# A change to a kernel

A Trainium2 kernel in raw Bass. Each change is traced through the code before it is run; then its result is given, and at the end why.

## The inputs

From the reference program:

~~~python
D_MODEL = 1024
BATCH = 1
SEQ = 2048
DEPTH = 1
EPS = 1e-6
HEAD_DIM = 64
LRU_WIDTH = 384
LRU_BLOCKS = 6
LRU_BLOCK = LRU_WIDTH // LRU_BLOCKS
CONV_WIDTH = 4
LRU_C = 8.0
FOX_HEADS = 6
FOX_WIDTH = FOX_HEADS * HEAD_DIM
Q_BLOCK = 128
GLA_HEADS = 4
GLA_DK = 64
GLA_DV = 64
GLA_KW = GLA_HEADS * GLA_DK
GLA_VW = GLA_HEADS * GLA_DV
GLA_RANK = 16
GLA_TAU = 16.0
GLA_CHUNK = 64
D_MIX = LRU_WIDTH + FOX_WIDTH + GLA_VW
SPLIT_SIZES = (LRU_WIDTH, LRU_WIDTH, FOX_WIDTH, FOX_WIDTH, FOX_WIDTH, FOX_HEADS,
               GLA_KW, GLA_KW, GLA_VW, GLA_RANK, GLA_VW)
D_IN = sum(SPLIT_SIZES)
D_FF = -(-8 * D_MODEL // (3 * 256)) * 256
N_MOD = 6
kernel_name = 'hybrid_rglru_fox_gla_block'
_drawn_inputs = setup_inputs
def setup_inputs(seed: int = 0) -> dict:
    key = jax.random.key(seed)
    ks = jax.random.split(key, 24)
    f32 = jnp.float32
    L = DEPTH
    def nrm(k, shape, fan_in, mult=1.0):
        return (jax.random.normal(k, shape, f32) * (mult * fan_in ** -0.5)).astype(f32)
    def gain(k, shape):
        return 1.0 + 0.02 * jax.random.normal(k, shape, f32)
    def small(k, shape):
        return 0.01 * jax.random.normal(k, shape, f32)
    a0 = jax.random.uniform(ks[12], (L, LRU_WIDTH), f32, minval=0.9, maxval=0.999)
    return {
        'x': jax.random.normal(ks[0], (BATCH, SEQ, D_MODEL), f32),
        'c': jax.random.normal(ks[1], (BATCH, D_MODEL), f32),
        'norm1_gain': gain(ks[2], (L, D_MODEL)),
        'norm2_gain': gain(ks[3], (L, D_MODEL)),
        'w_mod': nrm(ks[4], (L, D_MODEL, N_MOD * D_MODEL), D_MODEL, 0.5),
        'b_mod': small(ks[5], (L, N_MOD * D_MODEL)),
        'w_in': nrm(ks[6], (L, D_MODEL, D_IN), D_MODEL),
        'conv_w': nrm(ks[7], (L, CONV_WIDTH, LRU_WIDTH), CONV_WIDTH),
        'conv_b': small(ks[8], (L, LRU_WIDTH)),
        'lru_w_r': nrm(ks[9], (L, LRU_BLOCKS, LRU_BLOCK, LRU_BLOCK), LRU_BLOCK),
        'lru_b_r': small(ks[10], (L, LRU_WIDTH)),
        'lru_w_i': nrm(ks[11], (L, LRU_BLOCKS, LRU_BLOCK, LRU_BLOCK), LRU_BLOCK),
        'lru_b_i': small(ks[13], (L, LRU_WIDTH)),
        'lru_lambda': jnp.log(a0) - jnp.log1p(-a0),
        'fox_b_f': jax.random.uniform(ks[14], (L, FOX_HEADS), f32, minval=1.0, maxval=4.0),
        'fox_q_gain': gain(ks[15], (L, HEAD_DIM)),
        'fox_k_gain': gain(ks[16], (L, HEAD_DIM)),
        'gla_w_alpha': nrm(ks[17], (L, GLA_RANK, GLA_KW), GLA_RANK),
        'gla_b_alpha': small(ks[18], (L, GLA_KW)),
        'gla_out_gain': gain(ks[19], (L, GLA_DV)),
        'w_out': nrm(ks[20], (L, D_MIX, D_MODEL), D_MIX),
        'ffn_w_gate_up': nrm(ks[21], (L, D_MODEL, 2 * D_FF), D_MODEL),
        'ffn_w_down': nrm(ks[22], (L, D_FF, D_MODEL), D_FF),
    }
def setup_inputs(seed=0):
    import zlib
    import numpy as np
    out = dict(_drawn_inputs(seed))
    spreads = {}
    factors = {'norm1_gain': 8.0,
     'norm2_gain': 30.571,
     'b_mod': 4.809,
     'conv_b': 47.222,
     'lru_b_r': 58.62,
     'lru_b_i': 54.409,
     'fox_q_gain': 53.002,
     'fox_k_gain': 42.829,
     'gla_w_alpha': 2.673,
     'gla_b_alpha': 64.0,
     'gla_out_gain': 23.784,
     'fox_b_f': 3.896}
    for name, (base, spread) in spreads.items():
        noise = np.random.default_rng([zlib.crc32(name.encode()), seed]).standard_normal(out[name].shape)
        drawn = base * np.exp(spread * noise) if base else spread * noise
        out[name] = __import__('jax').numpy.asarray(drawn.astype(out[name].dtype))
    for name, factor in factors.items():
        out[name] = (out[name] * factor).astype(out[name].dtype)
    return out
~~~

## The kernel

This version passes the check below. Parts that the changes do not touch are left out, as marked.

~~~python
from contextlib import ExitStack
import numpy as np
import concourse.bass as bass
from concourse import mybir
F32 = mybir.dt.float32
F32R = mybir.dt.float32r
U32 = mybir.dt.uint32
ALU = mybir.AluOpType
ACT = mybir.ActivationFunctionType
AX = mybir.AxisListType
P = 128
D_MODEL = 1024
SEQ = 2048
EPS = 1e-6
HEAD_DIM = 64
LRU_WIDTH = 384
CONV_WIDTH = 4
LRU_C = 8.0
FOX_HEADS = 6
# ... lines 20 to 26 left out
BLK = 512
NBLK = SEQ // BLK
LRU_T = LRU_WIDTH // P
FOX_T = FOX_HEADS * HEAD_DIM // P
GLA_T = GLA_HEADS * HEAD_DIM // P
T_XA, T_YA = 0, LRU_T
T_FQ = T_YA + LRU_T
T_FK, T_FV = T_FQ + FOX_T, T_FQ + 2 * FOX_T
T_GQ = T_FV + FOX_T
T_GK, T_GV, T_GG = T_GQ + GLA_T, T_GQ + 2 * GLA_T, T_GQ + 3 * GLA_T
T_MISC = T_GG + GLA_T
N_PROJ = T_MISC + 1
# ... lines 39 to 50 stand in the diff
                  ("conv_b", LRU_T), ("b_r", LRU_T), ("b_i", LRU_T), ("lam", LRU_T), ("q_gain", 1),
                  ("k_gain", 1), ("b_alpha", GLA_T), ("out_gain", 1), ("b_f", 1)):
    VEC[_name] = _at
# ... lines 54 to 62 left out
def project_in(nc, vec, mod, xT, w_mod, w_in, consts, vec_in, proj):
    with ExitStack() as ctx:
        sb = lambda n, s, d=F32: ctx.enter_context(nc.sbuf_tensor(n, s, d))
        ps = lambda n, s, d=F32: ctx.enter_context(nc.psum_tensor(n, s, d))
        sem = lambda n: ctx.enter_context(nc.semaphore(n))
        two = lambda n: [sem(n + "_even"), sem(n + "_odd")]
# ... lines 69 to 97 left out
        tile_done, staged, stored = sem("tile_done"), sem("staged"), two("stored")
        with nc.Block() as block:
            @block.sync
            def _(sp):
# ... lines 102 to 117 left out
            def _(pool):
# ... lines 119 to 129 left out
            def _(act):
# ... lines 131 to 134 left out
                for n in range(NBLK):
# ... lines 136 to 144 left out
                    for k in range(KD):
                        last = nc.scalar.activation(h_hi[:, k, n * BLK:(n + 1) * BLK], x_kt[:, n % 2, k], ACT.Identity,
                                                    bias=mod[:, SHIFT1 + k:SHIFT1 + k + 1], scale=scale_a[:, k:k + 1])
# ... lines 148 to 166 left out
            def _(dve):
# ... lines 168 to 183 left out
                for n in range(NBLK):
                    xb, cols = x_kt[:, n % 2], slice(n * BLK, (n + 1) * BLK)
# ... lines 186 to 232 left out
def recurrent_branch(nc, vec, w_gates, proj, mix):
    with ExitStack() as ctx:
        sb = lambda n, s, d=F32: ctx.enter_context(nc.sbuf_tensor(n, s, d))
        ps = lambda n, s, d=F32: ctx.enter_context(nc.psum_tensor(n, s, d))
        sem = lambda n: ctx.enter_context(nc.semaphore(n))
# ... lines 238 to 250 left out
        conv_ready, gates_done, act_done, out_ready, stored = sem("lru_conv_ready"), sem("lru_gates_done"), sem("lru_act_done"), sem("lru_out_ready"), sem("lru_stored")
# ... lines 252 to 254 left out
        with nc.Block() as block:
            @block.sync
            def _(sp):
# ... lines 258 to 265 left out
            def _(pool):
# ... lines 267 to 273 left out
            def _(act):
# ... lines 275 to 293 left out
            def _(dve):
# ... lines 295 to 346 left out
            def _(pe):
# ... lines 348 to 356 left out
def fox_operands(nc, vec, consts, fox_rows, proj, q_split, k_split, bias_split, v_nat):
    HEADS2 = 2 * FOX_HEADS
    TILES = 2 * FOX_T
    with ExitStack() as ctx:
        sb = lambda n, s, d=F32: ctx.enter_context(nc.sbuf_tensor(n, s, d))
        ps = lambda n, s, d=F32: ctx.enter_context(nc.psum_tensor(n, s, d))
        sem = lambda n: ctx.enter_context(nc.semaphore(n))
# ... lines 364 to 368 left out
        ident = sb("fp_ident", [P, P])
# ... lines 370 to 374 left out
        bias_hi, bias_lo = (t[FF_ROW:FF_ROW + FOX_HEADS] for t in (hi, lo))
        ones_col = sb("fp_ones_col", [FF_ROW + FOX_HEADS, 1])
        ones_row = ones_col[FF_ROW:FF_ROW + FOX_HEADS].to_broadcast([FOX_HEADS, SEQ])
        gains = sb("fp_gains", [P, 2])
        banks = ps("fp_banks", [P, 8, BLK])
        loaded, v_loaded, squared, summed, mean_out = sem("fp_loaded"), sem("fp_v_loaded"), sem("fp_squared"), sem("fp_summed"), sem("fp_mean_out")
# ... lines 381 to 387 stand in the diff
                sp.dma_start(ident[:], consts[:, C_IDENT * P:(C_IDENT + 1) * P]).then_inc(consts_in, 16)
                sp.dma_start(rows_sel[:], fox_rows[:, 0:TILES * HEADS2].rearrange("p (t h) -> p t h", t=TILES)).then_inc(consts_in, 16)
                sp.dma_start(back_sel[:], fox_rows[0:HEADS2, TILES * HEADS2:].rearrange("h (t p) -> h t p", t=TILES)).then_inc(consts_in, 16)
                sp.dma_start(qk[:], proj[T_FQ:T_FQ + TILES].rearrange("t p n -> p t n")).then_inc(loaded, 16)
                sp.dma_start(v_raw[:], proj[T_FV:T_FV + FOX_T].rearrange("t p n -> p t n")).then_inc(v_loaded, 16)
                for t in range(TILES):
                    split, j = (q_split, k_split)[t // FOX_T], t % FOX_T
                    sp.wait_ge(hi_done, t + 1)
                    for h in range(2):
                        sp.dma_start(split[2 * j + h, 0], hi[HEAD_DIM * h:HEAD_DIM * (h + 1)].bitcast(F32)).then_inc(hi_out, 16)
                    sp.wait_ge(lo_done, t + 1)
                    for h in range(2):
                        sp.dma_start(split[2 * j + h, 1], lo[HEAD_DIM * h:HEAD_DIM * (h + 1)].bitcast(F32)).then_inc(lo_out, 16)
                sp.wait_ge(hi_out, 32 * TILES)
                sp.wait_ge(lo_out, 32 * TILES)
            @block.gpsimd
# ... lines 404 to 409 stand in the diff
                pool.wait_ge(f_out, 48)
                for t in range(TILES):
                    pool.wait_ge(hi_done, t + 1)
                    if t >= 1:
                        pool.wait_ge(lo_out, 32 * t)
                    nc.gpsimd.tensor_tensor(lo[:], qk[:, t], hi[:].bitcast(F32), ALU.subtract).then_inc(lo_done, 1)
            @block.scalar
            def _(act):
# ... lines 418 to 425 left out
                nc.scalar.activation(rstd, rstd, ACT.Exp, scale=-0.5).then_inc(ln_done, 1)
# ... lines 427 to 429 left out
                nc.scalar.activation(e_neg, e_neg, ACT.Exp, scale=-1.0).then_inc(ln_done, 1)
# ... lines 431 to 433 left out
                for t in range(TILES):
                    act.wait_ge(normed, t + 1)
                    if t >= 1:
                        act.wait_ge(lo_done, t)
                        act.wait_ge(hi_out, 32 * t)
                    nc.scalar.activation(hi[:], qk[:, t], ACT.Copy).then_inc(hi_done, 1)
# ... lines 440 to 446 stand in the diff
                nc.vector.tensor_scalar(gains[:, 0:1], vec[:, VEC["q_gain"]:VEC["q_gain"] + 1], HEAD_DIM ** -0.5, None, ALU.mult)
                nc.vector.tensor_copy(gains[:, 1:2], vec[:, VEC["k_gain"]:VEC["k_gain"] + 1])
                dve.wait_ge(f_out, 16)
                nc.vector.tensor_scalar(logit, logit, vec[FF_ROW:FF_ROW + FOX_HEADS, VEC["b_f"]:VEC["b_f"] + 1], None, ALU.add).then_inc(f_link, 1)
                dve.wait_ge(summed, TILES)
                nc.vector.tensor_scalar(mean, banks[0:HEADS2, 0:4].rearrange("p b n -> p (b n)"), EPS, None, ALU.add).then_inc(mean_out, 1)
                dve.wait_ge(ln_done, 2)
                nc.vector.tensor_tensor(newton, rstd, rstd, ALU.mult).then_inc(chain, 1)
                dve.wait_ge(chain, 1)
                nc.vector.tensor_tensor(newton, newton, mean, ALU.mult).then_inc(chain, 1)
                dve.wait_ge(chain, 2)
                nc.vector.tensor_scalar(newton, newton, -0.5, 1.5, ALU.mult, ALU.add).then_inc(chain, 1)
                dve.wait_ge(chain, 3)
                nc.vector.tensor_tensor(rstd, rstd, newton, ALU.mult).then_inc(rstd_done, 1)
                dve.wait_ge(ln_done, 4)
                nc.vector.tensor_scalar(err, e_neg, 1.0, None, ALU.add).then_inc(f_link, 1)
                dve.wait_ge(ln_done, 5)
                nc.vector.reciprocal(recip, err).then_inc(f_link, 1)
                nc.vector.scalar_tensor_tensor(out=err, in0=err, scalar=-1.0, in1=e_neg, op0=ALU.add, op1=ALU.subtract).then_inc(f_link, 1)
                dve.wait_ge(f_link, 4)
                nc.vector.tensor_tensor(err, err, recip, ALU.mult).then_inc(f_link, 1)
                dve.wait_ge(f_link, 5)
                nc.vector.tensor_scalar(recip, logit, 0.0, None, ALU.min).then_inc(f_link, 1)
                nc.vector.tensor_tensor(log1p, log1p, err, ALU.subtract).then_inc(f_link, 1)
                dve.wait_ge(f_link, 7)
                nc.vector.tensor_tensor(err, log1p, recip, ALU.subtract).then_inc(f_link, 1)
                dve.wait_ge(f_link, 8)
                dve.wait_ge(f_act, 1)
                nc.vector.tensor_tensor_scan(log1p, ones_row, err, 0.0, ALU.mult, ALU.add).then_inc(f_link, 1)
# ... lines 476 to 478 left out
                nc.vector.tensor_tensor(bias_lo, log1p, bias_hi.bitcast(F32), ALU.subtract).then_inc(f_hi, 1)
                for t in range(TILES):
                    dve.wait_ge(spread, t + 1)
                    nc.vector.scalar_tensor_tensor(out=qk[:, t], in0=qk[:, t], scalar=gains[:, t // FOX_T:t // FOX_T + 1],
                                                   in1=banks[:, 0:4].rearrange("p b n -> p (b n)"), op0=ALU.mult, op1=ALU.mult).then_inc(normed, 1)
                for n in range(4 * FOX_T):
# ... lines 485 to 493 stand in the diff
                pe.wait_ge(consts_in, 48)
                for t in range(TILES):
                    pe.wait_ge(squared, t + 1)
                    for b in range(NBLK):
# ... lines 498 to 508 left out
                for t in range(TILES):
                    if t >= 1:
                        pe.wait_ge(normed, t)
                    for b in range(NBLK):
                        last = nc.tensor.matmul(banks[:, b], back_sel[:, t], rstd[:, b * BLK:(b + 1) * BLK], start=True, stop=True)
                    last.then_inc(spread, 1)
                for n in range(4, 4 * FOX_T):
# ... lines 516 to 721 stand in the diff
    NG = NBLK
    CPG = BLK // GLA_CHUNK
    with ExitStack() as ctx:
        sb = lambda n, s, d=F32: ctx.enter_context(nc.sbuf_tensor(n, s, d))
        ps = lambda n, s, d=F32: ctx.enter_context(nc.psum_tensor(n, s, d))
        sem = lambda n: ctx.enter_context(nc.semaphore(n))
        gq, gk, gv, gg = (sb("ga_" + n, [P, SEQ]) for n in ("gq", "gk", "gv", "gg"))
        glow, w_a, b_a = sb("ga_glow", [GLA_RANK, SEQ]), sb("ga_w_a", [GLA_RANK, P]), sb("ga_b_a", [P, 1])
        ident, head_ones, mask = sb("ga_ident", [P, P]), sb("ga_head_ones", [P, P]), sb("ga_mask", [P, P])
# ... lines 731 to 744 left out
        turn_ps, o_ps, mean_ps = ps("ga_turn_ps", [P, 2, BLK]), ps("ga_o_ps", [P, BLK]), ps("ga_mean_ps", [P, BLK])
        base, loaded, made, copied, z_done, z_biased = sem("ga_base"), sem("ga_loaded"), sem("ga_made"), sem("ga_copied"), sem("ga_z_done"), sem("ga_z_biased")
        act_step, dve_step, cum_ready, turned, turn_read = sem("ga_act_step"), sem("ga_dve_step"), sem("ga_cum_ready"), sem("ga_turned"), sem("ga_turn_read")
        att_done, att_masked, kv_done, state_done, o_done = sem("ga_att_done"), sem("ga_att_masked"), sem("ga_kv_done"), sem("ga_state_done"), sem("ga_o_done")
        squared, mean_done, norm_act, o_normed, gated, stored = sem("ga_squared"), sem("ga_mean_done"), sem("ga_norm_act"), sem("ga_o_normed"), sem("ga_gated"), sem("ga_stored")
        chunks = lambda t: t.rearrange("p (c n) -> p c n", n=GLA_CHUNK)
        half = lambda h: slice(HEAD_DIM * h, HEAD_DIM * (h + 1))
        with nc.Block() as block:
            @block.sync
            def _(sp):
# ... lines 755 to 767 left out
            def _(pool):
# ... lines 769 to 778 left out
            def _(act):
# ... lines 780 to 808 left out
            def _(dve):
# ... lines 810 to 910 left out
        sb = lambda n, s, d=F32: ctx.enter_context(nc.sbuf_tensor(n, s, d))
        ps = lambda n, s, d=F32: ctx.enter_context(nc.psum_tensor(n, s, d))
        sem = lambda n: ctx.enter_context(nc.semaphore(n))
        two = lambda n: [sem(n + "_even"), sem(n + "_odd")]
# ... lines 915 to 923 left out
        in_consts, made, mix_in, mix_hi, mix_lo = sem("po_in_consts"), sem("po_made"), two("po_mix_in"), sem("po_mix_hi"), sem("po_mix_lo")
        w_in, hi_ready, lo_ready, x_in = two("po_w_in"), sem("po_hi_ready"), sem("po_lo_ready"), two("po_x_in")
        tile_done, x2_ready, stored, squared, added = sem("po_tile_done"), sem("po_x2_ready"), two("po_stored"), sem("po_squared"), sem("po_added")
# ... lines 927 to 1032 left out
def feed_forward(nc, vec, mod, mean_rstd, w_gate_up, w_down, x2, yT):
    UP, DOWN = KF, 2 * KD
    UNITS = UP + DOWN
    HALF = KF // 2
    with ExitStack() as ctx:
        sb = lambda n, s, d=F32: ctx.enter_context(nc.sbuf_tensor(n, s, d))
        ps = lambda n, s, d=F32: ctx.enter_context(nc.psum_tensor(n, s, d))
        sem = lambda n: ctx.enter_context(nc.semaphore(n))
        two = lambda n: [sem(n + "_even"), sem(n + "_odd")]
# ... lines 1042 to 1057 left out
        res_in, y_ready, stored = two("ff_res_in"), sem("ff_y_ready"), two("ff_stored")
        with nc.Block() as block:
# ... lines 1060 to 1149 left out
            def _(dve):
# ... lines 1151 to 1186 left out
            def _(pe):
# ... lines 1188 to 1212 left out
def lay_out(inputs):
    a = {k: np.asarray(v) for k, v in inputs.items()}
    f32 = np.float32
    cols = lambda v, n: v.reshape(n, P).T
# ... lines 1217 to 1232 left out
    parts = {
# ... lines 1234 to 1237 left out
        "b_alpha": cols(a["gla_b_alpha"][0], GLA_T), "out_gain": twice(a["gla_out_gain"][0]), "b_f": b_f,
    }
    gate_up = a["ffn_w_gate_up"][0].reshape(KD, P, 2, KF, P).transpose(3, 1, 2, 0, 4)
    down = a["ffn_w_down"][0].reshape(2, KF // 2, P, KD, P).transpose(3, 0, 2, 1, 4)
    p, q = np.arange(P)[:, None], np.arange(P)[None, :]
    same_head = p // HEAD_DIM == q // HEAD_DIM
# ... lines 1244 to 1249 stand in the diff
    head_of = 2 * np.arange(tiles6)[None, :] + np.arange(P)[:, None] // HEAD_DIM
    one_hot = head_of[:, :, None] == np.arange(2 * FOX_HEADS)
    fox_rows = np.zeros((P, tiles6 * 2 * FOX_HEADS + tiles6 * P), f32)
    fox_rows[:, :tiles6 * 2 * FOX_HEADS] = (one_hot / HEAD_DIM).reshape(P, -1)
    fox_rows[:2 * FOX_HEADS, tiles6 * 2 * FOX_HEADS:] = one_hot.transpose(2, 1, 0).reshape(2 * FOX_HEADS, -1)
# ... lines 1255 to 1267 left out
def build(nc, xT, vec_in, w_mod, w_in, w_gates, w_alpha, w_out, w_gate_up, w_down, consts, fox_rows, yT):
    proj = nc.dram_tensor("proj_dram", [N_PROJ, P, SEQ], F32).ap()
    xT = xT.rearrange("k p n -> p k n")
    with ExitStack() as ctx:
        vec = ctx.enter_context(nc.sbuf_tensor("vec", [P, N_VEC], F32))
        mod = ctx.enter_context(nc.sbuf_tensor("mod", [P, 6 * KD], F32))
        project_in(nc, vec, mod, xT, w_mod, w_in, consts, vec_in, proj)
        mix = nc.dram_tensor("mix_dram", [MIX_T, P, SEQ], F32).ap()
        x2 = nc.dram_tensor("x2_dram", [KD, P, SEQ], F32).ap()
        q_split = nc.dram_tensor("q_split_dram", [FOX_HEADS, 2, HEAD_DIM, SEQ], F32).ap()
# ... lines 1278 to 1284 stand in the diff
        mean_rstd = ctx.enter_context(nc.sbuf_tensor("mean_rstd", [P, SEQ], F32))
        project_out(nc, vec, mod, mean_rstd, xT, w_out, consts, mix, x2)
        feed_forward(nc, vec, mod, mean_rstd, w_gate_up, w_down, x2, yT)
def kernel(**inputs):
# ... lines 1289 to 1292 left out
    args = [nc.dram_tensor(f"in_{name}", a.shape, mybir.dt.from_np(a.dtype), kind="ExternalInput").ap() for name, a in arrays.items()]
    args.append(nc.dram_tensor("out_yT", (KD, P, SEQ), F32, kind="ExternalOutput").ap())
# ... lines 1295 to 1298 left out
~~~

## The check

Each version is built for the chip and then run in the instruction-level simulator with its race detector on. The run must end, and the outputs must be finite and agree with the reference within bounds. A version can fail by a data race, a semaphore race, a deadlock, NaN or inf, wrong values, a read of memory that it has not written, or a refusal by the build. The simulator fills memory that was never written with NaN and refuses most reads of bytes that still belong to an earlier tile.

## Change 1, to the kernel above

~~~diff
--- before.py
+++ after.py
@@ -39,12 +39,7 @@
 FF_ROW = 32
 MIX_T = LRU_T + FOX_T + GLA_T
 MASKED = -1.0e30
-C_MEAN, C_HEAD, C_IDENT, C_CAUSAL, C_CHUNK = range(5)
-N_CONST = 5
-C_MEAN, C_HEAD, C_IDENT, C_CAUSAL, C_CHUNK = range(5)
-N_CONST = 5
-C_MEAN, C_HEAD, C_IDENT, C_CAUSAL, C_CHUNK = range(5)
-N_CONST = 5
+C_MEAN, C_HEAD, C_IDENT, C_CAUSAL, C_CAUSAL_T, C_CHUNK = range(6)
 VEC = {}
 _at = 0
 for _name, _n in (("c", KD), ("g1", KD), ("g2", KD), ("b_mod", 6 * KD), ("conv_w", CONV_WIDTH * LRU_T),
@@ -381,7 +376,7 @@
         ln_done, rstd_done, spread, normed, hi_done, lo_done = sem("fp_ln_done"), sem("fp_rstd_done"), sem("fp_spread"), sem("fp_normed"), sem("fp_hi_done"), sem("fp_lo_done")
         hi_out, lo_out, v_t, v_hi_done, v_lo_done = sem("fp_hi_out"), sem("fp_lo_out"), sem("fp_v_t"), sem("fp_v_hi_done"), sem("fp_v_lo_done")
         f_act, f_link, f_hi, f_out, chain, consts_in = sem("fp_f_act"), sem("fp_f_link"), sem("fp_f_hi"), sem("fp_f_out"), sem("fp_chain"), sem("fp_consts_in")
-        v4 = v_nat[:, :, :, :].rearrange("p h t (w d) -> p h t w d", w=2)
+        v_hi, v_lo = v_nat[:, :, :, 0:HEAD_DIM], v_nat[:, :, :, HEAD_DIM + 2:2 * HEAD_DIM + 2]
         with nc.Block() as block:
             @block.sync
             def _(sp):
@@ -404,6 +399,8 @@
             def _(pool):
                 pool.dma_start(logit, proj[T_MISC, FF_ROW:FF_ROW + FOX_HEADS]).then_inc(f_out, 16)
                 nc.gpsimd.memset(ones_col[:], 1.0).then_inc(f_act, 1)
+                pool.wait_ge(f_act, 1)
+                nc.gpsimd.memset(v_nat[:, :, :, HEAD_DIM:HEAD_DIM + 2].rearrange("p h t d -> p (h t) d").bitcast(F32), 1.0).then_inc(f_act, 1)
                 pool.wait_ge(f_hi, 2)
                 pool.dma_start(bias_split[:, 0], bias_hi.bitcast(F32)).then_inc(f_out, 16)
                 pool.dma_start(bias_split[:, 1], bias_lo.bitcast(F32)).then_inc(f_out, 16)
@@ -440,7 +437,7 @@
                 for n in range(4 * FOX_T):
                     j, g = n // 4, n % 4
                     act.wait_ge(v_t, n + 1)
-                    nc.scalar.activation(v4[:, 2 * j:2 * j + 2, 4 * g:4 * g + 4, 0].rearrange("p h t d -> p t h d"),
+                    nc.scalar.activation(v_hi[:, 2 * j:2 * j + 2, 4 * g:4 * g + 4].rearrange("p h t d -> p t h d"),
                                          banks[:, 4 + n % 4].rearrange("p (t h d) -> p t h d", t=4, h=2), ACT.Copy).then_inc(v_hi_done, 1)
             @block.vector
             def _(dve):
@@ -485,9 +482,9 @@
                     j, g = n // 4, n % 4
                     dve.wait_ge(v_hi_done, n + 1)
                     for h in range(2):
-                        last = nc.vector.tensor_tensor(v4[:, 2 * j + h, 4 * g:4 * g + 4, 1],
+                        last = nc.vector.tensor_tensor(v_lo[:, 2 * j + h, 4 * g:4 * g + 4],
                                                        banks[:, 4 + n % 4].rearrange("p (t h d) -> p t h d", t=4, h=2)[:, :, h],
-                                                       v4[:, 2 * j + h, 4 * g:4 * g + 4, 0].bitcast(F32), ALU.subtract)
+                                                       v_hi[:, 2 * j + h, 4 * g:4 * g + 4].bitcast(F32), ALU.subtract)
                     last.then_inc(v_lo_done, 1)
             @block.tensor
             def _(pe):
@@ -516,206 +513,246 @@
                     pe.wait_ge(v_lo_done, n - 3)
                     transpose_v(n)
 def forgetting_attention(nc, consts, q_split, k_split, bias_split, v_nat, mix):
-    NQ = SEQ // P
-    CH = [(i, c, min(4, i + 1 - 4 * c)) for i in range(NQ) for c in range(i // 4 + 1)]
-    NCH = len(CH)
-    first = {i: min(m for m, x in enumerate(CH) if x[0] == i) for i in range(NQ)}
-    last_of = {i: max(m for m, x in enumerate(CH) if x[0] == i) for i in range(NQ)}
-    def ahead(m, by):
-        i, c, _ = CH[m]
-        if i + by >= NQ:
-            return []
-        mine = list(range(first[i + by], last_of[i + by] + 1))
-        return mine[c:] if m == last_of[i] else mine[c:c + 1]
-    mix_heads = mix[LRU_T:LRU_T + FOX_T].rearrange("t (w d) n -> (t w) d n", w=2)
+    HPB = 2
+    UNITS = [(hh, b) for hh in range(HPB) for b in range(NBLK)]
+    NU = len(UNITS)
+    TPB = BLK // P
+    VW = HEAD_DIM + 2
+    CHUNKS = [(u, i, c, min(BLK, (TPB * b + i + 1) * P - c * BLK)) for u, (hh, b) in enumerate(UNITS) for i in range(TPB) for c in range(b + 1)]
+    ITEMS = [(u, kt, max(0, kt - TPB * b)) for u, (hh, b) in enumerate(UNITS) for kt in range(TPB * (b + 1))]
+    NC, NI = len(CHUNKS), len(ITEMS)
+    chunks_of = lambda u: [n for n, x in enumerate(CHUNKS) if x[0] == u]
+    items_of = lambda u: [m for m, x in enumerate(ITEMS) if x[0] == u]
+    beside = {m: [] for m in range(NI)}
+    for u in range(NU - 1):
+        its, chs = items_of(u), chunks_of(u + 1)
+        per = -(-len(chs) // max(1, len(its) - 2))
+        for n, ch in enumerate(chs):
+            beside[its[n // per]].append(ch)
+    SB, TB = 2, 3
+    on_pool = lambda m: ITEMS[m][1] % 3 == 1
+    pool_count = lambda m: sum(on_pool(x) for x in range(m + 1))
+    dve_count = lambda m: m + 1 - pool_count(m)
+    POOL_ALL, DVE_ALL = pool_count(NI - 1), dve_count(NI - 1)
+    LOOPS = FOX_HEADS // HPB
     with ExitStack() as ctx:
         sb = lambda n, s, d=F32: ctx.enter_context(nc.sbuf_tensor(n, s, d))
         ps = lambda n, s, d=F32: ctx.enter_context(nc.psum_tensor(n, s, d))
         sem = lambda n: ctx.enter_context(nc.semaphore(n))
-        QS = 4
-        k_a = sb("fa_k_a", [P, FOX_HEADS, SEQ], F32R)
-        k_b = sb("fa_k_b", [HEAD_DIM + 2, FOX_HEADS, SEQ], F32R)
-        q_a = sb("fa_q_a", [P, QS, P], F32R)
-        q_b = sb("fa_q_b", [HEAD_DIM + 2, QS, P], F32R)
-        ident = sb("fa_ident", [P, P])
-        ident_r = sb("fa_ident_r", [P, P], F32R)
-        causal_r = sb("fa_causal_r", [P, P], F32R)
-        scores = sb("fa_scores", [P, 2, SEQ])
-        probs = sb("fa_probs", [P, 2, SEQ])
-        p_hi = sb("fa_p_hi", [P, 2, BLK], F32R)
-        p_lo = sb("fa_p_lo", [P, 2, BLK], F32R)
-        ch_max = sb("fa_ch_max", [P, 2, 4])
-        neg_max = sb("fa_neg_max", [P, 2])
-        ch_sum = sb("fa_ch_sum", [P, 4, 4])
-        row_sum, inv_sum = sb("fa_row_sum", [P, 1]), sb("fa_inv_sum", [P, 1])
-        part = sb("fa_part", [P, HEAD_DIM])
-        o_nat = sb("fa_o_nat", [P, 4, P])
-        o_t = sb("fa_o_t", [HEAD_DIM, 2, BLK])
-        s_ps = ps("fa_s_ps", [P, 3, BLK])
-        t_ps = ps("fa_t_ps", [P, 2, BLK])
-        o_ps = ps("fa_o_ps", [P, 2, BLK])
-        ot_ps = ps("fa_ot_ps", [P, BLK])
-        k_in, const_in, made, filled = sem("fa_k_in"), sem("fa_const_in"), sem("fa_made"), sem("fa_filled")
-        q_in = [sem("fa_q_in%d" % s) for s in range(QS)]
-        s_done, max_done, neg_done, exp_done = sem("fa_s_done"), sem("fa_max_done"), sem("fa_neg_done"), sem("fa_exp_done")
-        t_done, hi_done, lo_done, pv_done = sem("fa_t_done"), sem("fa_hi_done"), sem("fa_lo_done"), sem("fa_pv_done")
-        fin_link, fin_done, ot_done, ot_copied = sem("fa_fin_link"), sem("fa_fin_done"), sem("fa_ot_done"), sem("fa_ot_copied")
-        stored = [sem("fa_stored0"), sem("fa_stored1")]
+        two = lambda n: [sem(n + "_even"), sem(n + "_odd")]
+        k_a, q_a = sb("fa_k_a", [P, HPB, SEQ], F32R), sb("fa_q_a", [P, HPB, SEQ], F32R)
+        k_b, q_b = sb("fa_k_b", [HEAD_DIM + 4, HPB, SEQ], F32R), sb("fa_q_b", [HEAD_DIM + 4, HPB, SEQ], F32R)
+        MAXROW = HEAD_DIM + 2
+        ROWS_B = HEAD_DIM + 4
+        ident, ident_r = sb("fa_ident", [P, P]), sb("fa_ident_r", [P, P], F32R)
+        masks, masks_r = sb("fa_masks", [P, 2, P]), sb("fa_masks_r", [P, 2, P], F32R)
+        ch_max = sb("fa_ch_max", [P, 2, TPB, NBLK])
+        neg_max = sb("fa_neg_max", [P, 2, TPB])
+        m_cols = sb("fa_m_cols", [P, 2, TPB, ROWS_B], F32R)
+        probs = sb("fa_probs", [P, TB, BLK])
+        p_hi, p_lo = sb("fa_p_hi", [P, TB, BLK], F32R), sb("fa_p_lo", [P, TB, BLK], F32R)
+        inv_sum = sb("fa_inv_sum", [P, 2, TPB])
+        o_nat = sb("fa_o_nat", [P, NBLK, TPB, P])
+        o_t = sb("fa_o_t", [P, 2, BLK])
+        s_ps, st_ps = ps("fa_s_ps", [P, SB, BLK]), ps("fa_st_ps", [P, TB, BLK])
+        o_ps, ot_ps = ps("fa_o_ps", [P, 2, BLK]), ps("fa_ot_ps", [P, BLK])
+        o4 = lambda u: o_ps[:, u % 2, 0:TPB * VW].rearrange("p (t v) -> p t v", t=TPB)
+        const_in, made, filled = sem("fa_const_in"), sem("fa_made"), sem("fa_filled")
+        qk_in = two("fa_qk_in")
+        m_turned, m_copied = sem("fa_m_turned"), sem("fa_m_copied")
+        s_done, max_done, neg_done, hi_m, m_ready = sem("fa_s_done"), sem("fa_max_done"), sem("fa_neg_done"), sem("fa_hi_m"), sem("fa_m_ready")
+        st_done, exp_done, hi_done, lo_dve, lo_pool, pv_done = sem("fa_st_done"), sem("fa_exp_done"), sem("fa_hi_done"), sem("fa_lo_dve"), sem("fa_lo_pool"), sem("fa_pv_done")
+        inv_done, fin_done, ot_done, ot_copied, stored = sem("fa_inv_done"), sem("fa_fin_done"), sem("fa_ot_done"), sem("fa_ot_copied"), two("fa_stored")
         with nc.Block() as block:
             @block.sync
             def _(sp):
                 sp.dma_start(ident[:], consts[:, C_IDENT * P:(C_IDENT + 1) * P]).then_inc(const_in, 16)
-                sp.dma_start(scores[:, 0, 0:P], consts[:, C_CAUSAL * P:(C_CAUSAL + 1) * P]).then_inc(const_in, 16)
-                for half in range(2):
-                    sp.dma_start(k_a[HEAD_DIM * half:HEAD_DIM * (half + 1)].bitcast(F32), k_split[:, 0].rearrange("h d n -> d h n")).then_inc(k_in, 16)
-                sp.dma_start(k_b[0:HEAD_DIM].bitcast(F32), k_split[:, 1].rearrange("h d n -> d h n")).then_inc(k_in, 16)
-                for w in range(2):
-                    sp.dma_start(k_b[HEAD_DIM + w:HEAD_DIM + w + 1].bitcast(F32), bias_split[:, w].rearrange("(o h) n -> o h n", o=1)).then_inc(k_in, 16)
-                with sp.Fori(0, FOX_HEADS) as h:
-                    for i in range(NQ):
-                        sp.wait_ge(s_done, NCH * h + (last_of[i - QS] + 2 if i >= QS else 1))
-                        cols = slice(i * P, (i + 1) * P)
-                        sp.dma_start(q_a[:, i % QS].bitcast(F32), q_split[bass.ds(h, 1), :, :, cols].rearrange("o w d n -> (o w d) n")).then_inc(q_in[i % QS], 16)
-                        sp.dma_start(q_b[0:HEAD_DIM, i % QS].bitcast(F32), q_split[bass.ds(h, 1), 0, :, cols].rearrange("o d n -> (o d) n")).then_inc(q_in[i % QS], 16)
+                sp.dma_start(masks[:], consts[:, C_CAUSAL * P:(C_CAUSAL + 2) * P].rearrange("p (w n) -> p w n", w=2)).then_inc(const_in, 16)
+                sp.wait_ge(filled, 2)
+                with sp.Fori(0, LOOPS) as j:
+                    for hh in range(HPB):
+                        h = bass.ds(HPB * j + hh, 1)
+                        sp.wait_ge(st_done, NI * j + (items_of(NBLK * hh + NBLK - 1)[-1] + 1))
+                        one = lambda t: t.rearrange("o d n -> (o d) n")
+                        sp.dma_start(q_a[:, hh].bitcast(F32), q_split[h].rearrange("o w d n -> (o w d) n")).then_inc(qk_in[hh], 16)
+                        sp.dma_start(k_a[0:HEAD_DIM, hh].bitcast(F32), one(k_split[h, 0])).then_inc(qk_in[hh], 16)
+                        sp.dma_start(k_a[HEAD_DIM:P, hh].bitcast(F32), one(k_split[h, 0])).then_inc(qk_in[hh], 16)
+                        sp.dma_start(q_b[0:HEAD_DIM, hh].bitcast(F32), one(q_split[h, 0])).then_inc(qk_in[hh], 16)
+                        sp.dma_start(k_b[0:HEAD_DIM, hh].bitcast(F32), one(k_split[h, 1])).then_inc(qk_in[hh], 16)
+                        sp.dma_start(k_b[HEAD_DIM:MAXROW, hh].bitcast(F32), one(bias_split[h])).then_inc(qk_in[hh], 16)
             @block.gpsimd
             def _(pool):
-                nc.gpsimd.memset(o_nat[:], 0.0).then_inc(filled, 1)
+                nc.gpsimd.memset(q_b[HEAD_DIM:].bitcast(F32), 1.0).then_inc(filled, 1)
                 pool.wait_ge(filled, 1)
-                nc.gpsimd.memset(q_b[HEAD_DIM:HEAD_DIM + 2].bitcast(F32), 1.0).then_inc(filled, 1)
+                nc.gpsimd.memset(k_b[HEAD_DIM:].bitcast(F32), 1.0).then_inc(filled, 1)
+                pool.wait_ge(filled, 2)
+                nc.gpsimd.memset(m_cols[:].bitcast(F32), 1.0).then_inc(filled, 1)
+                with pool.Fori(0, LOOPS) as j:
+                    for m, (u, kt, r) in enumerate(ITEMS):
+                        if on_pool(m):
+                            pool.wait_ge(hi_done, NI * j + (m + 1))
+                            nc.gpsimd.tensor_tensor(p_lo[:, m % TB, r * P:BLK], probs[:, m % TB, r * P:BLK], p_hi[:, m % TB, r * P:BLK].bitcast(F32),
+                                                    ALU.subtract).then_inc(lo_pool, 1)
             @block.scalar
             def _(act):
+                act.sem_inc(ot_copied, 1)
+                act.sem_inc(m_copied, 1)
+                act.wait_ge(filled, 1)
                 for s in range(2):
                     act.sem_inc(stored[s], 16)
-                act.sem_inc(exp_done, 1)
-                act.sem_inc(ot_copied, 1)
-                with act.Fori(0, FOX_HEADS) as h:
-                    def exponentials(m):
-                        i, c, w = CH[m]
-                        if c == 0:
-                            act.wait_ge(neg_done, NQ * h + (i + 1))
-                            act.wait_ge(t_done, NCH * h + (last_of[i - 2] + 2 if i >= 2 else 1))
-                            act.wait_ge(fin_done, NQ * h + (i + 1))
-                        cols = slice(c * BLK, c * BLK + w * P)
-                        nc.scalar.activation(probs[:, i % 2, cols], scores[:, i % 2, cols], ACT.Exp, bias=neg_max[:, i % 2:i % 2 + 1],
-                                             accum_out=ch_sum[:, i % 4, c:c + 1]).then_inc(exp_done, 1)
-                    def copy_out(g):
-                        act.wait_ge(ot_done, 4 * h + (g + 1))
-                        act.wait_ge(stored[g % 2], 32 * h + (16 * (g // 2) + 16))
-                        nc.scalar.activation(o_t[:, g % 2], ot_ps[0:HEAD_DIM], ACT.Copy).then_inc(ot_copied, 1)
-                        act.wait_ge(ot_copied, 4 * h + (g + 2))
-                        act.dma_start(mix_heads[bass.ds(h, 1), :, g * BLK:(g + 1) * BLK].rearrange("o d n -> (o d) n"), o_t[:, g % 2]).then_inc(stored[g % 2], 16)
-                    exponentials(0)
-                    for m, (i, c, w) in enumerate(CH):
-                        for n in ahead(m, 1):
-                            exponentials(n)
-                        act.wait_ge(t_done, NCH * h + (m + 2))
-                        act.wait_ge(pv_done, NCH * h + (m + 1))
-                        nc.scalar.activation(p_hi[:, m % 2, 0:w * P], t_ps[:, m % 2, 0:w * P], ACT.Copy).then_inc(hi_done, 1)
-                        if m > 0 and m == last_of[i] and i % 4 == 1 and i > 4:
-                            copy_out(i // 4 - 1)
-                    copy_out(NQ // 4 - 1)
+                with act.Fori(0, LOOPS) as j:
+                    def copy_out(b):
+                        act.wait_ge(ot_done, NBLK * j + (NBLK + b + 1))
+                        act.wait_ge(stored[b % 2], 16 * (NBLK // 2) * j + (16 * (b // 2) + 16))
+                        nc.scalar.activation(o_t[:, b % 2], ot_ps[:], ACT.Copy).then_inc(ot_copied, 1)
+                        act.wait_ge(ot_copied, NBLK * j + (b + 2))
+                        act.dma_start(mix[bass.ds(j + LRU_T, 1), :, b * BLK:(b + 1) * BLK].rearrange("o p n -> (o p) n"), o_t[:, b % 2]).then_inc(stored[b % 2], 16)
+                    def copy_m(u):
+                        hh, b = UNITS[u]
+                        act.wait_ge(m_turned, NU * j + (u + 3))
+                        nc.scalar.activation(q_b[HEAD_DIM:ROWS_B, hh, b * BLK:(b + 1) * BLK], ot_ps[HEAD_DIM:ROWS_B], ACT.Copy).then_inc(m_copied, 1)
+                    copy_m(0)
+                    for m, (u, kt, r) in enumerate(ITEMS):
+                        cols = slice(r * P, BLK)
+                        act.wait_ge(st_done, NI * j + (NI + m + 1))
+                        act.wait_ge(pv_done, NI * j + (m + 1))
+                        nc.scalar.activation(probs[:, m % TB, cols], st_ps[:, m % TB, cols], ACT.Exp).then_inc(exp_done, 1)
+                        nc.scalar.activation(p_hi[:, m % TB, cols], st_ps[:, m % TB, cols], ACT.Exp).then_inc(hi_done, 1)
+                        if u > NBLK and m == items_of(u)[2]:
+                            copy_out(u - NBLK - 1)
+                        if u + 1 < NU and m == items_of(u)[-2]:
+                            copy_m(u + 1)
+                    copy_out(NBLK - 1)
                 for s in range(2):
-                    act.wait_ge(stored[s], 16 + 16 * (NQ // 8) * FOX_HEADS)
+                    act.wait_ge(stored[s], 16 + 16 * (NBLK // 2) * LOOPS)
             @block.vector
             def _(dve):
                 dve.wait_ge(const_in, 32)
                 nc.vector.tensor_copy(ident_r[:], ident[:]).then_inc(made, 1)
-                nc.vector.tensor_copy(causal_r[:], scores[:, 0, 0:P]).then_inc(made, 1)
-                dve.wait_ge(made, 2)
-                dve.wait_ge(filled, 2)
-                dve.sem_inc(max_done, 3)
-                dve.sem_inc(lo_done, 2)
-                dve.sem_inc(fin_done, 4)
-                with dve.Fori(0, FOX_HEADS) as h:
-                    def maxima(m):
-                        i, c, w = CH[m]
-                        if c == 0:
-                            dve.wait_ge(exp_done, NCH * h + (last_of[i - 2] + 2 if i >= 2 else 1))
-                        dve.wait_ge(s_done, NCH * h + (m + 2))
-                        nc.vector.tensor_scalar(scores[:, i % 2, c * BLK:c * BLK + w * P], s_ps[:, m % 3, 0:w * P], 1.0, None, ALU.mult, ALU.max,
-                                                accum_out=ch_max[:, i % 2, c:c + 1]).then_inc(max_done, 1)
-                        if m == last_of[i]:
-                            dve.wait_ge(max_done, NCH * h + (m + 4))
-                            nc.vector.tensor_reduce(neg_max[:, i % 2:i % 2 + 1], ch_max[:, i % 2, 0:c + 1], AX.X, ALU.max, negate=True).then_inc(neg_done, 1)
-                    def finish(i):
-                        n = i // 4 + 1
-                        dve.wait_ge(pv_done, NCH * h + (last_of[i] + 3))
-                        nc.vector.tensor_reduce(row_sum[:], ch_sum[:, i % 4, 0:n], AX.X, ALU.add).then_inc(fin_link, 1)
-                        dve.wait_ge(fin_link, 3 * NQ * h + (3 * i + 1))
-                        nc.vector.reciprocal(inv_sum[:], row_sum[:]).then_inc(fin_link, 1)
-                        dve.wait_ge(fin_link, 3 * NQ * h + (3 * i + 2))
-                        nc.vector.tensor_scalar(part[:], o_ps[:, i % 2, 0:HEAD_DIM], inv_sum[:], None, ALU.mult).then_inc(fin_link, 1)
-                        dve.wait_ge(fin_link, 3 * NQ * h + (3 * i + 3))
-                        nc.vector.scalar_tensor_tensor(out=o_nat[:, i % 4, 0:HEAD_DIM], in0=o_ps[:, i % 2, HEAD_DIM:P], scalar=inv_sum[:], in1=part[:],
-                                                       op0=ALU.mult, op1=ALU.add).then_inc(fin_done, 1)
-                    for i in range(2):
-                        maxima(i)
-                    for m, (i, c, w) in enumerate(CH):
-                        for n in ahead(m, 2):
+                nc.vector.tensor_copy(masks_r[:], masks[:]).then_inc(made, 1)
+                dve.sem_inc(max_done, SB)
+                dve.sem_inc(fin_done, 2)
+                dve.sem_inc(pv_done, TB)
+                dve.sem_inc(ot_done, NBLK)
+                dve.sem_inc(m_turned, 2)
+                dve.wait_ge(filled, 3)
+                with dve.Fori(0, LOOPS) as j:
+                    def maxima(n):
+                        u, i, c, w = CHUNKS[n]
+                        b = UNITS[u][1]
+                        dve.wait_ge(s_done, NC * j + (n + 1))
+                        nc.vector.tensor_reduce(ch_max[:, u % 2, i, c:c + 1], s_ps[:, n % SB, 0:w], AX.X, ALU.max).then_inc(max_done, 1)
+                        if n == chunks_of(u)[-1]:
+                            dve.wait_ge(max_done, NC * j + (n + 1 + SB))
+                            nc.vector.tensor_reduce(neg_max[:, u % 2], ch_max[:, u % 2, :, 0:b + 1], AX.X, ALU.max, negate=True).then_inc(neg_done, 1)
+                            dve.wait_ge(neg_done, NU * j + (u + 1))
+                            dve.wait_ge(m_turned, NU * j + (u + 1))
+                            nc.vector.tensor_copy(m_cols[:, u % 2, :, MAXROW], neg_max[:, u % 2]).then_inc(hi_m, 1)
+                            dve.wait_ge(hi_m, NU * j + (u + 1))
+                            nc.vector.tensor_tensor(m_cols[:, u % 2, :, MAXROW + 1], neg_max[:, u % 2], m_cols[:, u % 2, :, MAXROW].bitcast(F32), ALU.subtract).then_inc(m_ready, 1)
+                    def finish(u):
+                        hh, b = UNITS[u]
+                        dve.wait_ge(pv_done, NI * j + (items_of(u)[-1] + 1 + TB))
+                        nc.vector.reciprocal(inv_sum[:, u % 2], o4(u)[:, :, HEAD_DIM]).then_inc(inv_done, 1)
+                        dve.wait_ge(inv_done, NU * j + (u + 1))
+                        if hh == 0:
+                            dve.wait_ge(ot_done, NBLK * j + (b + 1))
+                        nc.vector.tensor_tensor(o_nat[:, b, :, HEAD_DIM * hh:HEAD_DIM * (hh + 1)], o4(u)[:, :, 0:HEAD_DIM],
+                                                inv_sum[:, u % 2, :, None].to_broadcast([P, TPB, HEAD_DIM]), ALU.mult).then_inc(fin_done, 1)
+                    for n in chunks_of(0):
+                        maxima(n)
+                    for m, (u, kt, r) in enumerate(ITEMS):
+                        for n in beside[m]:
                             maxima(n)
-                        dve.wait_ge(hi_done, NCH * h + (m + 1))
-                        nc.vector.tensor_tensor(p_lo[:, m % 2, 0:w * P], t_ps[:, m % 2, 0:w * P], p_hi[:, m % 2, 0:w * P].bitcast(F32), ALU.subtract).then_inc(lo_done, 1)
-                        if i >= 1 and m == first[i]:
-                            finish(i - 1)
-                    finish(NQ - 1)
+                        if not on_pool(m):
+                            dve.wait_ge(hi_done, NI * j + (m + 1))
+                            nc.vector.tensor_tensor(p_lo[:, m % TB, r * P:BLK], probs[:, m % TB, r * P:BLK], p_hi[:, m % TB, r * P:BLK].bitcast(F32),
+                                                    ALU.subtract).then_inc(lo_dve, 1)
+                        if u >= 1 and m == items_of(u)[1]:
+                            finish(u - 1)
+                    finish(NU - 1)
             @block.tensor
             def _(pe):
                 pe.wait_ge(made, 2)
                 pe.wait_ge(filled, 2)
-                pe.wait_ge(k_in, 80)
-                pe.sem_inc(s_done, 1)
-                pe.sem_inc(t_done, 1)
-                pe.sem_inc(pv_done, 2)
-                with pe.Fori(0, FOX_HEADS) as h:
-                    def score(m):
-                        i, c, w = CH[m]
-                        if c == 0:
-                            pe.wait_ge(q_in[i % QS], 128 * h + 32 * (i // QS + 1))
-                        pe.wait_ge(max_done, NCH * h + (m + 1))
-                        out, cols = s_ps[:, m % 3, 0:w * P], slice(c * BLK, c * BLK + w * P)
-                        diagonal = m == last_of[i]
-                        nc.tensor.matmul(out, q_a[:, i % QS], k_a[:, bass.ds(h, 1), cols].rearrange("p o n -> p (o n)"), start=True, stop=False)
-                        last = nc.tensor.matmul(out, q_b[:, i % QS], k_b[:, bass.ds(h, 1), cols].rearrange("p o n -> p (o n)"), start=False, stop=not diagonal)
+                pe.sem_inc(st_done, NI)
+                with pe.Fori(0, LOOPS) as j:
+                    def score(n):
+                        u, i, c, w = CHUNKS[n]
+                        hh, b = UNITS[u]
+                        if b == 0:
+                            pe.wait_ge(qk_in[hh], 96 * j + 96)
+                        pe.wait_ge(max_done, NC * j + (n + 1))
+                        out, keys = s_ps[:, n % SB, 0:w], slice(c * BLK, c * BLK + w)
+                        qt = slice((TPB * b + i) * P, (TPB * b + i + 1) * P)
+                        diagonal = c == b
+                        nc.tensor.matmul(out, q_a[:, hh, qt], k_a[:, hh, keys], start=True, stop=False)
+                        last = nc.tensor.matmul(out, q_b[0:MAXROW, hh, qt], k_b[0:MAXROW, hh, keys], start=False, stop=not diagonal)
                         if diagonal:
-                            last = nc.tensor.matmul(s_ps[:, m % 3, (w - 1) * P:w * P], ident_r[:], causal_r[:], start=False, stop=True)
+                            last = nc.tensor.matmul(s_ps[:, n % SB, w - P:w], ident_r[:], masks_r[:, 0], start=False, stop=True)
                         last.then_inc(s_done, 1)
+                    def score_t(m):
+                        u, kt, r = ITEMS[m]
+                        hh, b = UNITS[u]
+                        if m == items_of(u)[0]:
+                            pe.wait_ge(m_copied, NU * j + (u + 2))
+                        if m >= TB:
+                            pe.wait_ge(hi_done, NI * j + (m + 1 - TB))
+                        out, kts = st_ps[:, m % TB, r * P:BLK], slice(kt * P, (kt + 1) * P)
+                        qs = slice(b * BLK + r * P, (b + 1) * BLK)
+                        diagonal = kt >= TPB * b
+                        nc.tensor.matmul(out, k_a[:, hh, kts], q_a[:, hh, qs], start=True, stop=False)
+                        last = nc.tensor.matmul(out, k_b[:, hh, kts], q_b[:, hh, qs], start=False, stop=not diagonal)
+                        if diagonal:
+                            last = nc.tensor.matmul(st_ps[:, m % TB, r * P:(r + 1) * P], ident_r[:], masks_r[:, 1], start=False, stop=True)
+                        last.then_inc(st_done, 1)
                     def times_v(m):
-                        i, c, w = CH[m]
-                        if c == 0:
-                            pe.wait_ge(fin_done, NQ * h + (i + 3))
-                        pe.wait_ge(lo_done, NCH * h + (m + 3))
-                        for t in range(w):
-                            kt = 4 * c + t
-                            nc.tensor.matmul(o_ps[:, i % 2, 0:P], p_hi[:, m % 2, t * P:(t + 1) * P], v_nat[:, bass.ds(h, 1), kt].rearrange("p o n -> p (o n)"),
-                                             start=(kt == 0), stop=False)
-                            last = nc.tensor.matmul(o_ps[:, i % 2, 0:HEAD_DIM], p_lo[:, m % 2, t * P:(t + 1) * P],
-                                                    v_nat[:, bass.ds(h, 1), kt, 0:HEAD_DIM].rearrange("p o n -> p (o n)"), start=False, stop=(kt == i))
+                        u, kt, r = ITEMS[m]
+                        hh, b = UNITS[u]
+                        if kt == 0:
+                            pe.wait_ge(fin_done, NU * j + (u + 1))
+                        if on_pool(m):
+                            pe.wait_ge(lo_pool, POOL_ALL * j + pool_count(m))
+                        else:
+                            pe.wait_ge(lo_dve, DVE_ALL * j + dve_count(m))
+                        v_hi = v_nat[:, bass.ds(HPB * j + hh, 1), kt, 0:VW].rearrange("p o n -> p (o n)")
+                        v_lo = v_nat[:, bass.ds(HPB * j + hh, 1), kt, VW:VW + HEAD_DIM].rearrange("p o n -> p (o n)")
+                        for i in range(r, TPB):
+                            out, qt = o4(u)[:, i], slice(i * P, (i + 1) * P)
+                            nc.tensor.matmul(out, p_hi[:, m % TB, qt], v_hi, start=(kt == 0 and i == 0), stop=False, skip_group_check=True)
+                            nc.tensor.matmul(out[:, 0:HEAD_DIM], p_hi[:, m % TB, qt], v_lo, start=False, stop=False, skip_group_check=True)
+                            last = nc.tensor.matmul(out, p_lo[:, m % TB, qt], v_hi, start=False, stop=(kt == TPB * b + i), skip_group_check=True)
                         last.then_inc(pv_done, 1)
-                    def transpose_out(i):
-                        pe.wait_ge(fin_done, NQ * h + (i + 5))
-                        if i % 4 == 0:
-                            pe.wait_ge(ot_copied, 4 * h + (i // 4 + 1))
-                        last = nc.tensor.transpose(ot_ps[:, (i % 4) * P:(i % 4 + 1) * P], o_nat[:, i % 4], ident[:])
-                        if i % 4 == 3:
-                            last.then_inc(ot_done, 1)
-                    for i in range(2):
-                        score(i)
-                    for m, (i, c, w) in enumerate(CH):
-                        for n in ahead(m, 2):
+                    def turn_m(u):
+                        pe.wait_ge(m_ready, NU * j + (u + 1))
+                        pe.wait_ge(m_copied, NU * j + (u + 1))
+                        pe.wait_ge(ot_copied, NBLK * j + (1 + max(0, min(u - NBLK - 1, NBLK - 1))))
+                        for i in range(TPB):
+                            last = nc.tensor.matmul(ot_ps[0:ROWS_B, i * P:(i + 1) * P], m_cols[:, u % 2, i], ident_r[:], start=True, stop=True)
+                        last.then_inc(m_turned, 1)
+                    def turn_out(b):
+                        pe.wait_ge(fin_done, NU * j + (NBLK + b + 3))
+                        pe.wait_ge(m_copied, NU * j + (1 + min(NU, NBLK + b + 2)))
+                        pe.wait_ge(ot_copied, NBLK * j + (b + 1))
+                        for i in range(TPB):
+                            last = nc.tensor.transpose(ot_ps[:, i * P:(i + 1) * P], o_nat[:, b, i], ident[:])
+                        last.then_inc(ot_done, 1)
+                    for n in chunks_of(0):
+                        score(n)
+                    turn_m(0)
+                    score_t(0)
+                    score_t(1)
+                    for m, (u, kt, r) in enumerate(ITEMS):
+                        for n in beside[m]:
                             score(n)
-                        pe.wait_ge(exp_done, NCH * h + (m + 2))
-                        pe.wait_ge(lo_done, NCH * h + (m + 1))
-                        for t in range(w):
-                            o = (4 * c + t) * P
-                            last = nc.tensor.transpose(t_ps[:, m % 2, t * P:(t + 1) * P], probs[:, i % 2, o:o + P], ident[:])
-                        last.then_inc(t_done, 1)
-                        if m >= 1:
-                            times_v(m - 1)
-                        if i >= 2 and m == first[i]:
-                            transpose_out(i - 2)
-                    times_v(NCH - 1)
-                    transpose_out(NQ - 2)
-                    transpose_out(NQ - 1)
+                        if m + 2 < NI:
+                            score_t(m + 2)
+                        times_v(m)
+                        if u + 1 < NU and m == items_of(u)[-3]:
+                            turn_m(u + 1)
+                        if u > NBLK and m == items_of(u)[1]:
+                            turn_out(u - NBLK - 1)
+                    turn_out(NBLK - 1)
 def gated_linear_attention(nc, vec, consts, w_alpha, proj, mix):
     NCHUNK = SEQ // GLA_CHUNK
     GRP = 4
@@ -1244,6 +1281,7 @@
     consts = np.concatenate([
         np.full((P, P), 1.0 / D_MODEL), same_head / HEAD_DIM, p == q,
         np.where(q <= p, 0.0, MASKED),
+        np.where(p <= q, 0.0, MASKED),
         same_head & (p <= q),
     ], axis=1).astype(f32)
     tiles6 = 2 * FOX_T
@@ -1278,7 +1316,7 @@
         k_split = nc.dram_tensor("k_split_dram", [FOX_HEADS, 2, HEAD_DIM, SEQ], F32).ap()
         bias_split = nc.dram_tensor("bias_split_dram", [FOX_HEADS, 2, SEQ], F32).ap()
         recurrent_branch(nc, vec, w_gates, proj, mix)
-        with nc.sbuf_tensor("v_nat", [P, FOX_HEADS, SEQ // P, P], F32R) as v_nat:
+        with nc.sbuf_tensor("v_nat", [P, FOX_HEADS, SEQ // P, 2 * HEAD_DIM + 2], F32R) as v_nat:
             fox_operands(nc, vec, consts, fox_rows, proj, q_split, k_split, bias_split, v_nat)
             forgetting_attention(nc, consts, q_split, k_split, bias_split, v_nat, mix)
         gated_linear_attention(nc, vec, consts, w_alpha, proj, mix)
~~~

### Trace

1. The hunks in order.
   - Constants: `C_CAUSAL_T` is inserted, `C_CHUNK` becomes 5, and `N_CONST` goes.
   - `fox_operands`: `v4` becomes `v_hi` (columns 0:64) and `v_lo` (66:130); the pool queue gains a wait on `f_act` and a memset of columns 64:66; the ACT copy and DVE subtract are redirected.
   - `forgetting_attention`: rewritten over 8 units per trip and 3 trips, with transposed scores in `st_ps`, the maximum folded in through rows 66:68 of `q_b`, and the sum taken through a ones column.
   - `lay_out`: a transposed causal block is added.
   - `build`: `v_nat` widens from 128 to 130.

2. Constants. The concatenation order is now mean, head, ident, causal, transposed causal, chunk, which matches `range(6)`. The `masks` DMA takes columns 3P:5P. In `score`, `ident_r`ᵀ·`masks_r[:, 0]` gives 0 where q<=p, with p the query. In `score_t`, p is the key and `p <= q` is open. No printed line uses `N_CONST`; hidden lines are not guessed at.

3. `v_nat`. Does anything read an unwritten column? Hi covers 0:64, the memset 64:66 and lo 66:130. `times_v` reads 0:66 and 66:130, so every column has a writer. The (h t) merge is legal, since the strides are 16·130 and 130. Growth is 768 bytes per partition, which is small.

4. Can the second `f_act` increment disturb `dve.wait_ge(f_act, 1)`? The pool memset of `v_nat` is issued only after `pool.wait_ge(f_act, 1)`, so value 1 always comes from `ones_col`. The memset's columns are disjoint from the ACT and DVE writes. Nothing printed waits for 2; the readers are in the next block, beyond the block's end.

5. Space in attention. PSUM is 2+3+2+1 = 8 banks. SBUF: the four q/k tensors take 65536 bytes, the rest about 36 KB and `v_nat` 49920, roughly 152 KB in all, well below the limit.

6. Loads. `sp.wait_ge(st_done, NI*j + ...)` with NI=80: j=0 waits for 40 and 80, both met by `pe.sem_inc(st_done, NI)`. At j=1, hh=0 waits for 120, which is 80 plus the 40 items of units 0..3, the last readers of hh=0. At hh=1 it waits for 160, all of trip 0. Six DMAs give 96 per trip, and `qk_in[hh]` is waited at 96j+96; the next trip's DMAs cannot be issued before that wait has passed. The DMAs write `q_b` rows 0:64, and ACT writes rows 64:68, so they are disjoint. `k_b` rows 64:66 are bias, with the memset ordered by `filled` 2; rows 66:68 stay 1.0.

7. Maximum path. `score(n)` waits for `max_done` n+1 with a pre-increment of 2, so chunk n-2 has been read. The reduce into `neg_max` waits for n+1+2, all its chunks. `hi_m` orders the copy before the subtract. `m_cols[u%2]` is rewritten after `m_turned` u+1, of which 2 are pre-incremented: units 0..u-2 turned, so the slot is free. `neg_max` and `ch_max` of unit u-2 are rewritten by the same DVE that read them, with reads earlier in the queue, and its own waits on `max_done` and `neg_done` cover those reads. `turn_m` yields 68 rows: rows 64,65 are 1.0, and 66,67 are the hi and lo of minus the maximum. ACT copies rows 64:68 to `q_b` on the same partitions. In `score_t` those rows multiply bias, bias, 1, 1: the intended sum. Natural scores read only `q_b[0:66]`, where the copy rewrites the same 1.0, and every `score` of the unit precedes its `turn_m` on PE.

8. `ot_ps` is shared by both turns; can one overwrite the other? In PE order, unit u runs `turn_out(u-5)` at its item 1, then `turn_m(u+1)` at item -3. `turn_m(6)` waits for `ot_copied` 4j+2, so copy 0 is out; `turn_m(7)` waits for 4j+3. `turn_out(0)` waits for `m_copied` 8j+7, the copies of units 0..5 plus the initial 1; `turn_out(3)` uses min 8. At j=1, `turn_m(0)` waits for `ot_copied` 5, all four copies. Each use is closed.

9. Deadlock test on unit 0 (items 0..3). Unit 1 has 8 chunks, and per = ceil(8/2) = 4, so they sit beside items 0 and 1. PE runs `turn_m(1)` after item 1. At item 2, `score_t(4)` waits for `m_copied` 8j+3. ACT does `copy_m(1)` after item 2's exponentials, which need `st_done` for item 2, issued at trip start of item 0, and `pv_done` for item -1, the pre-increment. That resolves. For larger units per keeps the chunks at or before item -3, so `m_ready` is reachable. `finish(u-1)` on DVE at item 1 waits for `times_v` of the previous unit, already ahead on PE; `turn_out` waits for that finish.

10. Items. ACT waits for `pv_done` m+1 with 3 pre-incremented, so item m-3 is consumed and its three-slot `probs`, `p_hi` and `p_lo` are free. `score_t(m)` waits for `hi_done` of m-3; for m=0..2 of the next trip, `times_v(79)` already implied all of `hi_done`. Pool and DVE wait only on `hi_done`, not `exp_done`, although they read `probs`. Is that a race? The `probs` activation precedes the `p_hi` activation on ACT, whose queue is FIFO, so the later one's completion covers it.

11. Split consumers: item kt%3==1 goes to pool, and `lo_pool`/`lo_dve` count separately, with `POOL_ALL`/`DVE_ALL` per trip. Neither semaphore has two producers. `pv_done`, `ot_done` and `m_turned` are pre-incremented by DVE and later incremented by PE, but PE's first increment of each follows a DVE result (`lo_dve`, `fin_done`, `m_ready`) issued after those increments.

12. Accumulation. Four groups share one bank at columns 66i, with `start` only at kt=0, i=0. The Trainium skill says that one clear covers the whole bank and later groups on disjoint columns overwrite where bits are clear. At kt=0, r=0, so i=0..3 each overwrite, then add. The lo matmul and `p_lo` matmul add. 264 columns fit one bank. Column 64 sums p_hi+p_lo. `times_v` for unit u waits for `fin_done` 8j+u+1 less 2, freeing bank u%2.

13. Output. `o_nat[:, b]` is rewritten at hh=0 after `ot_done` 4j+b+1 (4 pre). Transposed rows are hh·64+d, stored in `mix` tile LRU_T+j. `stored` waits 32j+16(b//2)+16 with 16 pre, correct for two stores per slot per trip. Only one operand of the DVE normalisation is in PSUM, and no GpSimd operand is.

14. Forecast. No fault was found. The riskiest access is the shared `ot_ps` bank, closed by `pe.wait_ge(ot_copied, NBLK * j + (1 + max(0, min(u - NBLK - 1, NBLK - 1))))` and the `m_copied` waits. What remains is builder acceptance of details such as `None` indexing and hidden uses of `N_CONST`. A pass is expected.

Verdict before the run: it passes the check (chance of passing: 80 in 100).

### Result

The version passed the check.

## Why change 1 passed

A near version failed with a data race:

~~~text
RaceCondition: Serialization hazard (Pool instruction with Q7 core 0 writing SBUF partitions 64-79 then Pool instruction with Q7 core 4 writing SBUF partitions 64-79): the earlier instruction is Pool instruction #63 and engine Pool is only synchronized with Pool instructions through #62 when the current instruction issues; two Q7 cores both reading, or both writing, the same 16 SBUF partitions at the same time can corrupt data and hang the Pool engine (seen on trn2 hardware). Make the Pool engine wait for the earlier instruction's completion before it issues the current one.
Earlier instruction:
[cut]
~~~

From that version to this one:

~~~diff
--- before.py
+++ after.py
@@ -586,4 +586,5 @@
                 pool.wait_ge(filled, 1)
                 nc.gpsimd.memset(k_b[HEAD_DIM:].bitcast(F32), 1.0).then_inc(filled, 1)
+                pool.wait_ge(filled, 2)
                 nc.gpsimd.memset(m_cols[:].bitcast(F32), 1.0).then_inc(filled, 1)
                 with pool.Fori(0, LOOPS) as j:
~~~

The easiest place to break was the row of three Pool memsets at the head of `forgetting_attention`. `nc.gpsimd.memset(k_b[HEAD_DIM:]...)` starts at partition 64 and covers 4 partitions, so Q7 core 0 writes it, since cores are counted from the operand's start partition. `nc.gpsimd.memset(m_cols[:]...)` starts at partition 0 and covers 128, so core 4 writes partitions 64-79. The buffers do not overlap, but two different cores write the same 16-partition group.

The Trainium skill's GPSIMD page says consecutive Pool instructions are no barrier between cores. The message supplies the deciding rule: two cores both writing the same 16 partitions at once can corrupt data and hang the engine.

`pool.wait_ge(filled, 2)` keeps it right: `filled` reaches 2 only when the `k_b` memset has completed. The near version lacks only that line. Its message names core 0, then core 4, on partitions 64-79, with Pool synchronized only through the instruction before the earlier one. The two instructions are cut, but the pair is very likely `k_b` then `m_cols`. The other adjacent pair, `q_b` then `k_b`, starts at 64 both times, so core 0 does both, and it has its own wait. Pool work in the loop starts at partition 0, as `m_cols` does.

On a chip. No chip run of this version is shown, and a pass in the simulator leaves that open.

The trace in hindsight. The deciding place was not examined, however. Step 6 takes `filled` only as ordering loads against "the memset", and step 13 notes only that no GpSimd operand lies in PSUM. No step compares the start partitions of `k_b[HEAD_DIM:]` (64) and `m_cols[:]` (0) or cites the new wait between them. The recounts hold: 80 items a trip, 8 PSUM banks, and `ot_copied` 2 and 3 for `turn_m(6)` and `turn_m(7)`. Steps 7 to 12 close the other risks. Step 2 left uses of `N_CONST` on hidden lines open, and step 14 left `None` indexing open; the pass settles that the build accepts both. Step 4 leaned on the block's end for the readers of `v_nat`.

To carry over. When consecutive Pool instructions have operands with different start partitions, map each to Q7 cores from its own start, and check for a completion wait wherever two cores write one 16-partition group, even in different buffers.
